# A change to a kernel

A Trainium2 kernel in raw Bass. Each change is traced through the code before it is run; then its result is given, and at the end why.

## The inputs

From the reference program:

~~~python
D_MODEL = 1024
BATCH = 1
SEQ = 256
DEPTH = 2
N_MEM = 256
XA_HEADS = 4
XA_HD = D_MODEL // XA_HEADS
W_A = D_MODEL
H_A = 8
HD_A = W_A // H_A
CONV_A = 4
C_RG = 8.0
W_B = D_MODEL // 2
POOL_WINDOWS = (2, 4, 8, 16)
G_B = len(POOL_WINDOWS)
HD_B = W_B // G_B
IN_AB = 2 * W_A + W_B
OUT_AB = W_A + W_B
CONV_C = 31
D_FF = 3 * D_MODEL
CONV_F = 3
EPS = 1e-6
N_EVEN = (DEPTH + 1) // 2
N_ODD = DEPTH // 2
DEPTH_2 = 1
HEAD_DIM = 64
BLOCK = 128
DIL_PATTERNS = ((128, 1), (512, 4), (2048, 16))
N_DIL_GROUPS = 3
DIL_HEADS_PER_GROUP = 8
DIL_HEADS = N_DIL_GROUPS * DIL_HEADS_PER_GROUP
DIL_WIDTH = DIL_HEADS * HEAD_DIM
DIL_MERGED = DIL_HEADS_PER_GROUP * HEAD_DIM
SWA_WINDOW = 128
SWA_Q_HEADS = 16
SWA_KV_HEADS = 2
SWA_Q_WIDTH = SWA_Q_HEADS * HEAD_DIM
SWA_KV_WIDTH = SWA_KV_HEADS * HEAD_DIM
IN_WIDTHS = (DIL_WIDTH, DIL_WIDTH, DIL_WIDTH, SWA_Q_WIDTH, SWA_KV_WIDTH, SWA_KV_WIDTH, D_MODEL, D_MODEL)
IN_WIDTH = sum(IN_WIDTHS)
MOE_GROUPS = 4
EXPERTS_PER_GROUP = 8
def setup_inputs(seed=0):
    out = dict(first_inputs(seed))
    for name, value in second_inputs(seed + 1).items():
        if name != "x":
            out[name + "_2"] = value
    return out
def setup_inputs(seed=0):
    import zlib
    import numpy as np
    out = dict(_drawn_inputs(seed))
    spreads = {}
    factors = {'a_gate_x_b': 8.0,
     'a_gate_a_b': 8.0,
     'c_norm': 8.501,
     'c_b_pw1': 14.597,
     'c_ln_b': 7.907,
     'c_b_pw2': 2.7,
     'xa_norm': 8.0,
     'xa_mem_norm': 6.512,
     'f_dw_b': 8.106,
     'b_group_2': 8.0,
     'b_router_2': 2.939,
     'c_dw_b': 8.0,
     'c_ln_g': 3.129}
    for name, (base, spread) in spreads.items():
        noise = np.random.default_rng([zlib.crc32(name.encode()), seed]).standard_normal(out[name].shape)
        drawn = base * np.exp(spread * noise) if base else spread * noise
        out[name] = __import__('jax').numpy.asarray(drawn.astype(out[name].dtype))
    for name, factor in factors.items():
        out[name] = (out[name] * factor).astype(out[name].dtype)
    return out
~~~

## The kernel

This version passes the check below. Parts that the changes do not touch are left out, as marked.

~~~python
from contextlib import ExitStack, contextmanager
import numpy as np
import concourse.bass as bass
from concourse import mybir
F32 = mybir.dt.float32
F32R = mybir.dt.float32r
ACT = mybir.ActivationFunctionType
ALU = mybir.AluOpType
AX = mybir.AxisListType
P = 128
T = 256
TT = T // P
D = 1024
KC = D // P
SLAB = 1024
EPS = 1e-6
NEG = -1e30
FF = 3 * D
FJ = FF // P
NE = 32
DE = 512
CAP = 64
# ... lines 23 to 31 stand in the diff
HALF = RAW // 2
RING = 32
SPLIT = 4
AHEAD = 3
SLOPES_DIL = [2.0 ** (-8.0 * (h + 1) / 24) for h in range(24)]
SLOPES_SWA = [2.0 ** (-8.0 * (h + 1) / 16) for h in range(16)]
PHASES = [("abin", 20), ("gk", 12), ("v0", 8), ("about", 12), ("q0", 8), ("wo0", 8),
          ("f0", 3 * FJ), ("pw1", 16), ("k1", 8), ("cw", CW), ("v1", 8), ("pw2", 8), ("q1", 8), ("wo1", 8),
          ("f1", 3 * FJ), ("win", 62), ("brd", 4), ("brs", 8), ("wout", 8), ("moe", EXPERT * NE)]
S0, _n = {}, 0
for _name, _k in PHASES:
    S0[_name] = _n
    _n += _k
# ... lines 45 to 51 stand in the diff
C0, _n = {}, 0
for _name, _k in COLS:
    C0[_name] = _n
    _n += _k
NCOL = _n
USES, USE0 = [], {}
def _uses(name, who):
    USE0[name] = len(USES)
# ... lines 60 to 87 left out
_uses("pw1", "v" * 16)
_uses("k1", "v" * 8)
_uses("v1", "v" * 4)
# ... lines 91 to 126 left out
def slot_of(s):
    return s % (HALF if SHORT0 <= s < SHORT1 else RAW)
# ... lines 129 to 145 left out
class At:
    def __init__(self, base, step=0, i=None):
        self.base, self.step, self.i = base, step, i
    def __add__(self, k):
        return At(self.base + k, self.step, self.i)
    def of(self, f):
        a = f(self.base)
        if self.i is None:
            return a
        return self.i * (f(self.base + self.step) - a) + a
class Program:
    def __init__(self, eng, chain):
        self.eng, self.chain, self.count, self.last, self.before = eng, chain, {}, None, []
    def done(self, ins, sem=None):
        sem = self.chain if sem is None else sem
        if self.last is not None:
            self.before = self.before[-1:] + [(self.last, self.count[self.last.name])]
        ins.then_inc(sem, 1)
        base, k = self.count.get(sem.name, (None, 0))
        self.count[sem.name] = (base, k + 1)
        self.last = sem
    def fence(self, back=0):
        if self.last is not None:
            sem, (base, k) = self.before[-back] if back else (self.last, self.count[self.last.name])
            self.eng.wait_ge(sem, k if base is None else base + k)
# ... lines 171 to 173 left out
        before = {s.name: self.count.get(s.name, (None, 0))[1] for s in raised}
# ... lines 175 to 183 left out
        self.last = last
def program(nc, stream, cols_in, konst_in, masks_in, x_in, mem_in, router_in, out):
    ctx = ExitStack()
    with ctx:
        first_free = (nc.sbuf_base + 63) // 64 * 64
        def sb(name, where, at_kb, shape, dt=F32):
            return nc.alloc_sbuf_tensor_at(name, shape, dt, offset=first_free + OFF[where] + int(at_kb * KB))
        sems = {}
        def S(name):
            if name not in sems:
                sems[name] = ctx.enter_context(nc.semaphore(name))
            return sems[name]
        raw = sb("raw", "raw", 0, [P, RAW, SLAB])
# ... lines 197 to 199 left out
        ah = sb("ah", "ah", 0, [P, KC, T], F32R)
# ... lines 201 to 203 left out
        yh = sb("yh", "yh", 0, [P, 12, T], F32R)
        yl = sb("yl", "yl", 0, [P, 12, T], F32R)
        mem = sb("mem_t", "arena", 16, [P, KC, T])
        mem1 = sb("mem_t1", "arena", 34, [P, KC, T])
# ... lines 208 to 211 left out
        q_t = sb("q_t", "arena", 0, [P, KC, T])
        sq = sb("sq", "arena", 0, [P, KC, T])
        k_t = sb("k_t", "arena", 8, [P, KC, T])
        v_m = sb("v_m", "arena", 16, [P, TT, D])
        z = sb("z", "arena", 24, [P, 20, T])
        xr = sb("xr", "arena", 0, [P, KC, T])
# ... lines 218 to 225 stand in the diff
        uf = sb("uf", "arena", 29, [P, 2, T])
        hid = sb("hid", "arena", 31, [P, 2, T])
        q2 = sb("q2", "arena", 0, [P, 20, T])
        k2 = sb("k2", "arena", 20, [P, 13, T])
        v2 = sb("v2", "arena", 33, [P, TT, 1664])
        gt = sb("gt", "mh", 0, [P, 16, T])
        sc = sb("sc", "raw", 24, [P, 2, 2, 3, 3 * P])
        pt2 = sb("pt2", "raw", 42, [P, 4, 3 * P])
        hf = sb("hf", "arena", 8, [P, KC, T])
        htok_hi = sb("h_by_token_hi", "arena", 0, [P, TT, D], F32R)
        htok_lo = sb("h_by_token_lo", "arena", 16, [P, TT, D], F32R)
        onehot = sb("onehot", "arena", 24, [P, 2, TT, 4 * CAP], F32R)
        silu = sb("silu", "arena", 28, [P, DE])
        hide = sb("hidden_e", "arena", 30, [P, DE])
        ht = sb("hidden_turned", "arena", 32, [P, DE // P, 2 * CAP])
        back = sb("slots_to_tokens", "arena", 34, [P, 2, T], F32R)
        ye_hi = sb("expert_out_hi", "arena", 36, [P, D], F32R)
        ye_lo = sb("expert_out_lo", "arena", 40, [P, D], F32R)
        zeros = sb("zeros", "arena", 44, [P, T], F32R)
        xg = sb("gathered", "ah", 0, [P, 2, KC, 4, CAP])
        dense_h = sb("dense_h", "wh", 0, [P, KC, T])
        dense_silu = sb("dense_silu", "arena", 0, [P, TT, DE])
        dense_hid = sb("dense_hidden", "arena", 4, [P, TT, DE])
        dense_turned = sb("dense_turned", "arena", 16, [P, DE // P, T])
        ring_m = sb("ring_m", "mh", 0, [P, 4, SLAB])
        ring_y = sb("ring_y", "yh", 0, [P, 6, SLAB])
        ring_w = sb("ring_w", "wh", 0, [P, 8, SLAB])
        ring_h = sb("ring_h", "arena", 8, [P, 2, SLAB])
        idle = max(HALF, S0["moe"] - SHORT1)
        ring = [raw[:, n, :] for n in range(idle, RAW)] + [ring_m[:, n, :] for n in range(4)] + \
            [raw[:, n, :] for n in range(idle)] + [ring_y[:, n, :] for n in range(6)] + \
# ... lines 257 to 269 left out
        ones = sb("ones", "tmp", 0, [P, P])
# ... lines 271 to 281 left out
        pw = [ctx.enter_context(nc.psum_tensor(f"pw{n}", [P, 512], F32)) for n in range(4)]
        acc = [ctx.enter_context(nc.psum_tensor(f"acc{n}", [P, 512], F32)) for n in range(4)]
        def acc_of(n):
            return acc[n // 2][:, (n % 2) * T:(n % 2) * T + T]
        def col(name, n=0, step=0, i=None):
            if i is None:
                return cols[:, C0[name] + n:C0[name] + n + 1]
            return cols[:, bass.ds(i * step + (C0[name] + n), 1)]
# ... lines 290 to 305 left out
        def wait_raw(eng, s):
            eng.wait_ge(raw_in[slot_of(s.base)], s.of(lambda n: 16 * fills_of(n)))
# ... lines 308 to 310 left out
        def wait_slab(eng, s):
            eng.wait_ge(slab_done, s.of(lambda n: n + 1))
# ... lines 313 to 315 left out
            n |= 1
            if n < KC - 1:
                eng.wait_ge(acc_full, (KC - 1) * ACCS[phase] + n + 1)
            else:
                wait_slab(eng, At(S0[phase] + dict(PHASES)[phase] - 1))
        def wait_new_x(eng, phase, c):
# ... lines 322 to 331 stand in the diff
            return S0["moe"] + (24 * p - 8 if p else 0)
        def moe_schedule(prog, raised, last, period):
            period(0, None)
            period(1, None)
            with prog.loop(3, raised, last) as i:
                for p in range(2, 6):
# ... lines 338 to 342 left out
        def score_bank(m, g, e):
            if m > 4:
                return pw[e]
            return acc[2 * ((g if m < 4 else 1) % 2) + e]
# ... lines 347 to 350 left out
        def keys_of(qt):
            return slice(0, P) if qt == 0 else slice(P, 3 * P)
# ... lines 353 to 358 left out
        def _(sp):
            def load(s, d=None):
# ... lines 361 to 369 left out
                src = stream[d.base] if d.i is None else \
                    stream[bass.ds(d.i * d.step + d.base, 1), :, :].rearrange("a p n -> (a p) n")
                sp.dma_start(raw[:, slot_of(b), :], src).then_inc(raw_in[slot_of(b)], 16)
# ... lines 373 to 375 left out
            early, late = S0["cw"] // RAW - 1, -(-(S0["cw"] + CW) // RAW) + 1
# ... lines 377 to 395 left out
            def load_expert(m, d):
# ... lines 397 to 403 left out
                elif RAW - idle + 4 <= n < RAW + 4:
                    wait_split(sp, At(max(s for s in range(S0["moe"]) if slot_of(s) == n - (RAW - idle) - 4)))
# ... lines 406 to 409 left out
                src = stream[d.base] if d.i is None else \
                    stream[bass.ds(d.i * d.step + d.base, 1), :, :].rearrange("a p n -> (a p) n")
                sp.dma_start(ring[n], src).then_inc(moe_in[n // 2], 16)
# ... lines 413 to 434 left out
        def _(act):
            A = Program(act, S("scalar_chain"))
            def split(s):
                if s.base >= S0["moe"] or is_conv(s.base):
                    return
                wait_raw(act, s)
                if S0["v1"] <= s.base < S0["v1"] + SPLIT:
                    wait_slab(act, s + -(SPLIT + CW))
                elif s.base >= SPLIT:
                    wait_slab(act, s + -SPLIT)
                A.done(act.activation(wh[:, s.base % SPLIT, :], raw[:, slot_of(s.base), :], ACT.Copy), w_hi)
# ... lines 446 to 476 left out
            def mem_hi(l, c):
                act.wait_ge(S("mem_normed"), KC * l + c + 1)
                src = mem1 if l else mem
                A.done(act.activation(mh[:, c, :], src[:, c, :], ACT.Copy, scale=col(f"mem_norm{l}", c)), S("m_hi"))
            def gelu(h):
                wait_emptied(act, USE0["abin"] + 12 + h)
                A.done(act.activation(z[:, h, :], z[:, h, :], ACT.Gelu_apprx_tanh), S("gate_gelu"))
            for n in range(20):
# ... lines 485 to 487 left out
                if n + 1 in TAP_AT:
                    h = TAP_AT.index(n + 1)
                    wait_emptied(act, USE0["abin"] + 4 + h)
                    A.done(act.activation(xr[:, h, :], z[:, 8 + h, :], ACT.Identity, bias=col("a_conv_b", h),
                                          scale=col("a_conv_w", h * CONV_A + CONV_A - 1)), S("xr_first"))
# ... lines 493 to 506 left out
            for n in range(4):
# ... lines 508 to 511 left out
                for h in (2 * n, 2 * n + 1):
# ... lines 513 to 518 left out
                    A.done(act.activation(t[2 + h % 2][:], pw[u % 4][:, T:2 * T], ACT.Tanh, bias=hba[:, h:h + 1],
                                          scale=0.5), empty_a)
                    A.fence()
                    A.done(act.activation(a_t[:, h, :], t[2 + h % 2][:], ACT.Exp, bias=n4sp[:, h:h + 1],
                                          scale=n4sp[:, h:h + 1]))
                    A.done(act.activation(z[:, 8 + h, :], t[2 + h % 2][:], ACT.Tanh, bias=p4sp[:, h:h + 1],
                                          scale=p4sp[:, h:h + 1]), S("gates_through"))
                    split(At(k0_slab(h) + AHEAD))
                wait_emptied(act, USE0["gk"] + 5 * n + 2)
# ... lines 528 to 542 left out
            def cross(l):
                name, n_u = f"x{l}", USE0[f"x{l}"]
                for h in range(XH + 1):
                    if h < XH:
                        for qt in range(TT):
                            r, b = 2 * h + qt, pw[(n_u + x_score(h) + qt) % 4]
                            act.wait_ge(S("cross_max"), 2 * XH * l + r + 1)
                            A.done(act.activation(prob[:, h % 2, qt, :], b[:, 0:T], ACT.Exp,
                                                  bias=nmax[:, qt:qt + 1], accum_out=den[:, qt:qt + 1]), empty_a)
                    if h >= 1:
                        for qt in range(TT):
                            k = x_turn(h - 1) + qt
                            act.wait_ge(mm_done, MM0[name] + k + 1)
                            A.done(act.activation(pt[:, (h - 1) % 2, :, qt * P:qt * P + P],
                                                  pw[(n_u + k) % 4][:, 0:T].rearrange("p (a q) -> p a q", a=TT),
                                                  ACT.Copy), empty_a)
                        k = x_turn(h - 1) + 2
                        act.wait_ge(mm_done, MM0[name] + k + 1)
                        A.done(act.activation(yh[:, 2 * h - 2:2 * h, :],
                                              pw[(n_u + k) % 4][:, :].rearrange("p (a q) -> p a q", a=2),
                                              ACT.Copy), S("cross_hi"))
            def glu(name, J):
                base = S0[name]
                def step(j, i=None):
# ... lines 567 to 576 left out
                    A.done(act.activation(yh[:, j % 4, :], hid[:, j % 2, :], ACT.Copy), S("ffn_hid_hi"))
# ... lines 578 to 596 left out
            cross(0)
            row_splits("wo0")
            squares(x, lambda c: wait_new_x(act, "wo0", c), "f_norm0")
            glu("f0", FJ)
            squares(x, lambda c: wait_new_x(act, "f0", c), "c_norm")
            def glu_tanh(c):
# ... lines 603 to 639 stand in the diff
                A.done(act.activation(sq[:, c, :], cv[:, c, :], ACT.Square), sq_ready)
            split(At(S0["v1"] + 5))
            split(At(S0["v1"] + 6))
            for c in range(KC):
                act.wait_ge(S("ln_scaled"), c + 1)
                A.done(act.activation(cv[:, c, :], cv[:, c, :], ACT.Silu, bias=col("c_ln_b", c),
                                      scale=col("c_ln_g", c)))
                A.fence()
                A.done(act.activation(yh[:, c, :], cv[:, c, :], ACT.Copy), S("ln_hi"))
                if c % 2 == 1:
                    split(At(S0["v1"] + 7 + c // 2))
# ... lines 651 to 661 left out
            def turned_out2(m, g):
# ... lines 663 to 665 left out
                for e in range(2):
                    A.done(act.activation(pt2[:, tile_no(m, g, e), :], turn_bank(m, e)[:, 0:3 * P], ACT.Copy), S("a2_pt"))
            def exps(m, qt):
                act.wait_ge(S("a2_max"), 2 * m + qt + 1)
                for e in range(2):
                    s_ap, n = sc[:, m % 2, e, 0:groups(m), keys_of(qt)], 2 * qt + e
                    A.done(act.activation(s_ap, s_ap, ACT.Exp, bias=nmax4[:, n:n + 1], accum_out=den4[:, n:n + 1]),
# ... lines 673 to 722 left out
            for j in range(4):
                act.wait_ge(S("h_turned"), j + 1)
                A.done(act.activation(htok_hi[:, j // 2, 512 * (j % 2):512 * (j % 2) + 512], pw[j][:, :], ACT.Copy,
                                      scale=rcol[:, j // 2:j // 2 + 1]), S("h_turned_hi"))
# ... lines 727 to 793 left out
        def _(pool):
            G = Program(pool, S("pool_chain"))
            def split(s):
                if s.base >= S0["moe"] or is_conv(s.base) or s.base % 2 == 0:
                    return
                pool.wait_ge(w_hi, s.of(lambda n: split_no(n) + 1))
                G.done(pool.tensor_tensor(wl[:, s.base % SPLIT, :], raw[:, slot_of(s.base), :],
                                          wh[:, s.base % SPLIT, :].bitcast(F32), ALU.subtract), w_lo_p)
# ... lines 802 to 813 left out
            for n in range(20):
# ... lines 815 to 817 left out
                if n in (7, 10, 13, 16):
                    g = (n - 7) // 3
                    wait_emptied(pool, USE0["abin"] + g)
                    src = z[:, 16 + g, :]
                    for j in range(g + 1):
                        d, dst = 1 << j, t[2 + j % 2][:]
# ... lines 824 to 826 left out
                        src = dst
                    G.fence()
                    G.done(pool.tensor_tensor(src, src, inv[:, g, :], ALU.mult))
                    G.fence()
                    G.done(pool.tensor_tensor(z[:, 16 + g, :], src, z[:, 16 + g, :], ALU.subtract), S("pooled"))
                if n in (10, 13, 16, 19):
                    g = (n - 10) // 3
                    pool.wait_ge(S("pooled_hi"), g + 1)
                    G.done(pool.tensor_tensor(yl[:, 8 + g, :], z[:, 16 + g, :], yh[:, 8 + g, :].bitcast(F32),
# ... lines 836 to 840 left out
            for n in range(KC):
# ... lines 842 to 845 left out
                for c in range(2 * n - 6, 2 * n - 4) if 3 <= n < 7 else ():
                    G.done(pool.tensor_tensor(mem1[:, c, :], mem1[:, c, :], mem_rstd[:], ALU.mult),
# ... lines 848 to 850 left out
            def glu(name, J):
                base = S0[name]
                def step(j, i=None):
# ... lines 854 to 861 left out
                    G.done(pool.tensor_tensor(yl[:, j % 4, :], hid[:, j % 2, :], yh[:, j % 4, :].bitcast(F32),
# ... lines 863 to 865 left out
                    step(j)
                with G.loop(trips, {w_lo_p: 6, S("ffn_hid_lo"): 4}, S("ffn_hid_lo")) as i:
                    for j in range(4, 8):
                        step(j, i)
                for j in range(rest, J):
                    step(j)
# ... lines 872 to 887 stand in the diff
            for n in range(6, 8 + AHEAD):
                split(At(S0["v1"] + n))
            splits(S0["pw2"], 8)
            rstd("xa1")
            splits(S0["q1"], 16)
            rstd("f1")
# ... lines 894 to 900 left out
        def _(dve):
            V = Program(dve, S("vector_chain"))
            def split(s):
                if s.base >= S0["moe"] or is_conv(s.base) or s.base % 2 == 1:
                    return
                dve.wait_ge(w_hi, s.of(lambda n: split_no(n) + 1))
                V.done(dve.tensor_tensor(wl[:, s.base % SPLIT, :], raw[:, slot_of(s.base), :],
                                         wh[:, s.base % SPLIT, :].bitcast(F32), ALU.subtract), w_lo_v)
# ... lines 909 to 911 left out
            def norm_mean(name, bank=0):
                dve.wait_ge(stat_full, NORMS[name] + 1)
                V.fence()
                V.done(dve.tensor_scalar(ms, acc[bank][:, 0:2], 1.0 / D, EPS, ALU.mult, ALU.add), ms_ready)
# ... lines 916 to 920 left out
            def norm_spread(name, dst, bank=0):
                norm_diag(name)
                norm_take(name, dst, bank)
            def norm_take(name, dst, bank=0):
                dve.wait_ge(bc_full, spread_no(name))
                V.fence()
                V.done(dve.tensor_copy(dst, acc[bank][:, T:2 * T]), rstd_b_ready)
                V.fence()
            def pair_lo_parts(pair, gain):
                for c in range(KC):
                    dve.wait_ge(pair_hi, KC * PAIRS[pair] + c + 1)
                    V.done(dve.scalar_tensor_tensor(al[:, c, :], x[:, c, :], col(gain, c),
                                                    ah[:, c, :].bitcast(F32), ALU.mult, ALU.subtract), pair_lo)
            def take_sums(phase, bias=None):
                for c in range(KC):
# ... lines 936 to 939 left out
                    if bias is None:
                        ins = dve.tensor_tensor(x[:, c, :], acc_of(c), x[:, c, :], ALU.add)
                    else:
                        ins = dve.scalar_tensor_tensor(x[:, c, :], acc_of(c), col(bias, c), x[:, c, :],
                                                       ALU.add, ALU.add)
                    V.done(ins, acc_out)
            def col_out(name, n, dst, scale=None, by=None, slab=None):
# ... lines 947 to 949 left out
                if by is None:
                    ins = dve.tensor_copy(dst, b)
                elif scale is None:
                    ins = dve.tensor_tensor(dst, b, by, ALU.mult)
                else:
                    ins = dve.scalar_tensor_tensor(dst, b, scale, by, ALU.mult, ALU.mult)
                V.done(ins, empty_v)
            dve.memset(ones[:], 1.0).then_inc(S("ones"), 1)
# ... lines 958 to 1000 left out
                    V.done(dve.tensor_scalar(hbc, cols[:, C0["c_b_pw1"] + 8:C0["c_b_pw1"] + 16], 0.5, None, ALU.mult))
                    V.done(dve.tensor_scalar(nsink, cols[:, C0["sinks"]:C0["sinks"] + 16], -1.0, None, ALU.mult),
                           S("decay"))
            def mem_lo(l, c):
                dve.wait_ge(S("m_hi"), KC * l + c + 1)
                src = mem1 if l else mem
# ... lines 1007 to 1047 left out
            def v0_out(half):
                wait_slab(dve, At(S0["v0"] + 4 * half + 3))
# ... lines 1050 to 1105 left out
            def values_out(name, half):
                wait_slab(dve, At(S0[name] + 4 * half + 3))
# ... lines 1108 to 1144 left out
            def glu(name, J):
# ... lines 1146 to 1163 left out
                def gate(j, jj, g, i):
# ... lines 1165 to 1168 left out
                    for k in range(CONV_F):
                        w = col(f"f_dw_w{l}", j * CONV_F + CONV_F - 1 - k, 4 * CONV_F, i)
                        V.fence()
                        if k == 0:
                            V.done(dve.tensor_scalar(cf[:, j % 2, :], gpad[:, j % 2, 2:T + 2], w,
                                                     col(f"f_dw_b{l}", j, 4, i), ALU.mult, ALU.add))
                        else:
                            V.done(dve.scalar_tensor_tensor(cf[:, j % 2, :], gpad[:, j % 2, 2 - k:T + 2 - k], w,
                                                            cf[:, j % 2, :], ALU.mult, ALU.add),
# ... lines 1178 to 1206 left out
                if n < 4:
                    mem_lo(1, 2 * n)
                    mem_lo(1, 2 * n + 1)
            take_sums("wo0")
            normed_pair("f0", "f0", "f_norm0")
            glu("f0", FJ)
# ... lines 1213 to 1218 stand in the diff
                if n == 2:
                    norm_spread("c", rstd_b[:])
                if 2 <= n < 18:
                    for k in ([0, 1, 2] if n == 2 else [n] if n < 16 else []):
                        c, ta, tb = k // 2, t[2 * (k // 2 % 2)][:], t[2 * (k // 2 % 2) + 1][:]
                        V.fence()
                        col_out("pw1", k, tb if k % 2 else ta, by=rstd_b[:])
                        if k % 2:
# ... lines 1227 to 1233 stand in the diff
            split(At(S0["v1"]))
            split(At(S0["v1"] + 2))
            dve.wait_ge(S("ln_mean"), 1)
            for c in range(KC):
                V.done(dve.scalar_tensor_tensor(cv[:, c, :], acc[0][:, 0:T], -1.0 / D, cv[:, c, :],
                                                ALU.mult, ALU.add), S("ln_centred"))
            split(At(S0["v1"] + 4))
            norm_mean("ln", bank=1)
            norm_spread("ln", t[0][:], bank=1)
            for c in range(KC):
                V.done(dve.tensor_tensor(cv[:, c, :], cv[:, c, :], t[0][:], ALU.mult), S("ln_scaled"))
                if c == 1:
                    values_out("v1", 0)
                if c == 3:
                    split(At(S0["v1"] + 6))
            for c in range(KC):
                dve.wait_ge(S("ln_hi"), c + 1)
                V.done(dve.tensor_tensor(yl[:, c, :], cv[:, c, :], yh[:, c, :].bitcast(F32), ALU.subtract),
                       S("ln_lo"))
                if c % 2 == 1:
                    split(At(S0["v1"] + 7 + c // 2))
            values_out("v1", 1)
            splits(S0["pw2"], 8)
            take_sums("pw2", "c_b_pw2")
# ... lines 1258 to 1268 left out
            for c in range(KC):
                V.done(dve.scalar_tensor_tensor(x[:, c, :], x[:, c, :], col("final_norm", c), rstd_b[:],
# ... lines 1271 to 1534 left out
        def _(pe):
# ... lines 1536 to 1554 left out
            def drain(u):
                for who, sem in (("v", empty_v), ("a", empty_a)):
                    if u and emptied(u - 1, who):
                        pe.wait_ge(sem, emptied(u - 1, who))
            def col_slab(s, u, hi, lo, wait_n=None, first_ready=None):
# ... lines 1560 to 1567 left out
            def col_phase(name, n, hi, lo, ready=None, hook=None, straight=None, s_off=0, u_off=0):
# ... lines 1569 to 1571 left out
                for k in range(straight):
                    if u0 + k >= 4:
                        wait_emptied(pe, u0 + k - 4)
                    col_slab(At(s0 + k), u0 + k, hi, lo, None, ready if k == 0 else None)
                    if hook:
                        hook(k)
                if n > straight:
                    with pe.Fori(0, (n - straight) // 4) as i:
                        for j in range(straight, straight + 4):
                            col_slab(At(s0 + j, 4, i), u0 + j, hi, lo, i * 4 + (v0 + j - 3))
            def row_slab(s, k, first, last):
                wait_split(pe, s)
                for n in range(KC):
                    ins = tile3(acc_of(n), s, n, yh[:, k, :], yl[:, k, :], first and n % 2 == 0, last,
                                skip_group_check=True)
                    if last and n < KC - 1:
                        ins.then_inc(acc_full, 1)
                ins.then_inc(slab_done, 1)
# ... lines 1590 to 1597 left out
            def pair_ready(pair):
                return lambda k: pe.wait_ge(pair_lo, KC * PAIRS[pair] + k + 1)
            def value_slab(s, kk, banks, hi, lo):
                wait_split(pe, s)
                slot = s.base % SPLIT
                for e in range(2):
                    k, w = 2 * kk + e, slice(e * 512, e * 512 + 512)
                    for q in range(TT):
                        dst, tk = banks[q][:, :], slice(q * P, q * P + P)
                        pe.matmul(dst, hi[:, k, tk], wh[:, slot, w], start=(k == 0), stop=False)
                        pe.matmul(dst, hi[:, k, tk], wl[:, slot, w], start=False, stop=False)
                        last = pe.matmul(dst, lo[:, k, tk], wh[:, slot, w], start=False, stop=(k == KC - 1))
                last.then_inc(slab_done, 1)
            def values(s0, u0, hi, lo, half, hook=None):
                for q in range(TT):
                    wait_emptied(pe, u0 + 2 * half + q - 4)
                for kk in range(4):
# ... lines 1615 to 1662 stand in the diff
                    norm_spread("ln", 1)
            def cross(l):
                name, n_u = f"x{l}", USE0[f"x{l}"]
                wait_emptied(pe, n_u - 1)
                for h in range(XH + 1):
                    if h < XH:
# ... lines 1669 to 1694 left out
            def h_cols(h, dc):
                return slice(h * 256 + dc * P, h * 256 + dc * P + P)
            def glu(name, J, pair, hook=None):
                base, u0 = S0[name], USE0[name]
                v0 = emptied(u0 - 1, "v")
                drain(u0)
# ... lines 1701 to 1731 left out
            pe.wait_ge(S("ones"), 1)
# ... lines 1733 to 1742 left out
            col_phase("abin", 20, ah, al, pair_ready("abin"), abin_hook, straight=8)
            for n in range(4):
                s, u = At(gate_slab(n)), USE0["gk"] + 5 * n
                wait_split(pe, s)
                for e in range(2):
# ... lines 1748 to 1750 left out
                    for g in range(2):
                        last = tile3(pw[(u + e) % 4][:, g * T:g * T + T], s, 2 * e + g, yh[:, h, :], yl[:, h, :],
# ... lines 1753 to 1756 left out
                tile3(pw[(u + 2) % 4][:, 0:T], s, 4, yh[:, 8 + n, :], yl[:, 8 + n, :], True, True) \
# ... lines 1758 to 1763 left out
            for half in range(2):
                if half:
                    for q in range(TT):
                        wait_emptied(pe, USE0["v0"] + q - 4)
                banks = [pw[(USE0["v0"] + q) % 4] if half else acc[2 + q] for q in range(TT)]
                for kk in range(4):
                    value_slab(At(S0["v0"] + 4 * half + kk), kk, banks, mh, ml)
# ... lines 1771 to 1775 left out
            def cross_layer(l):
                sq_sums(f"xa{l}")
                col_phase(f"q{l}", 8, ah, al, pair_ready(f"q{l}"), spread_hook(f"xa{l}"))
                cross(l)
                row_phase(f"wo{l}", range(8),
                          lambda k: wait_emptied(pe, USE0[f"x{l}"] + x_turn(k // 2) + 2), f"xa{l}")
                sq_sums(f"f{l}")
                glu(f"f{l}", FJ, f"f{l}", lambda: norm_spread(f"f{l}"))
            cross_layer(0)
# ... lines 1785 to 1791 stand in the diff
            cross_layer(1)
            sq_sums("final")
            norm_spread("final")
            sq_sums("mix")
            col_phase("win", 32, ah, al, pair_ready("win"), spread_hook("mix"))
            for b in range(3):
                values(S0["win"] + 32 + 4 * b, USE0["win"] + 32 + 2 * b, ah, al, 0)
            s, u = At(S0["win"] + 44), USE0["win"] + 38
            wait_emptied(pe, u - 4)
            col_slab(s, u, ah, al)
            s, u = s + 1, u + 1
            wait_split(pe, s)
            for q in range(TT):
                wait_emptied(pe, u + q - 4)
                dst, slot, tk = pw[(u + q) % 4][:, 0:P], s.base % SPLIT, slice(q * P, q * P + P)
                for k in range(KC):
                    w = slice(k * P, k * P + P)
                    pe.matmul(dst, ah[:, k, tk], wh[:, slot, w], start=(k == 0), stop=False)
                    pe.matmul(dst, ah[:, k, tk], wl[:, slot, w], start=False, stop=False)
                    last = pe.matmul(dst, al[:, k, tk], wh[:, slot, w], start=False, stop=(k == KC - 1))
            last.then_inc(slab_done, 1)
            def fill(m, k):
                for phase, n in FILLS[m][k:k + 1]:
                    if phase == "win":
# ... lines 1816 to 1819 left out
                        for k in range(KC):
                            last = tile3(pw[3][:, 0:T], s, k, ah[:, k, :], al[:, k, :], k == 0, k == KC - 1)
# ... lines 1822 to 1832 left out
            def scores(m, g):
# ... lines 1834 to 1840 left out
                for qt in range(TT):
                    for e in range(2):
                        qc, kc, half = heads_at(kind, heads_of(m)[e], g)
                        last = pe.matmul(score_bank(m, g, e)[:, keys_of(qt)], q2[half:half + 64, qc, qt * P:qt * P + P],
                                         k2[half:half + 64, kc, 0:P * (qt + 1)], start=True, stop=True,
                                         skip_group_check=True)
# ... lines 1847 to 1872 left out
            drain(USE0["win"] + 41)
# ... lines 1874 to 1945 left out
            def both(s, stationary, bank, first, last):
                wait_expert(pe, s)
                for h in range(2):
                    for e in range(2):
                        rows = slice(CAP * e, CAP * e + CAP)
                        ins = pe.matmul(pw[bank + h][rows, :], stationary(e),
                                        ring[(s.base + e - S0["moe"]) % RING][:, 512 * h:512 * h + 512], start=first, stop=last,
                                        skip_group_check=True)
                        if h == 1:
                            ins.then_inc(slab_done, 1)
            def turn(p):
# ... lines 1957 to 1975 left out
            def scatter(p, i):
# ... lines 1977 to 1979 left out
                for c in range(KC):
                    for part in (ye_hi, ye_lo):
                        last = pe.matmul(acc_of(c), part[:, c * P:c * P + P], back[:, p % 2, :],
                                         start=False, stop=(p == PAIRS_E - 1 and part is ye_lo),
                                         skip_group_check=True)
# ... lines 1985 to 2030 left out
            pe.wait_ge(S("zeros"), 1)
# ... lines 2032 to 2049 left out
            with pe.If(over > 0):
# ... lines 2051 to 2053 left out
                with pe.Fori(0, NE) as i:
                    pe.wait_ge(S("dense_in"), i * (16 * EXPERT) + 16 * EXPERT)
                    for q in range(TT):
                        for h in range(2):
                            for k in range(KC):
                                last = pe.matmul(pw[2 * q + h][:, :], dense_h[:, k, q * P:q * P + P],
                                                 raw[:, k, 512 * h:512 * h + 512], start=(k == 0), stop=(k == KC - 1))
# ... lines 2061 to 2068 left out
                    for k in range(DE // P):
                        for c in range(KC):
                            last = pe.matmul(acc_of(c), raw[:, 8 + k, c * P:c * P + P], dense_turned[:, k, :],
                                             start=False, stop=False, skip_group_check=True)
# ... lines 2073 to 2086 left out
def _channels(v):
    return np.asarray(v).reshape(-1, P).T
def _col_slabs(w):
    k, n = w.shape
    return w.reshape(k // P, P, n // P, P).transpose(2, 1, 0, 3).reshape(n // P, P, SLAB)
def _row_slabs(w):
    return w.reshape(-1, P, SLAB)
def _value_slabs(w):
    return w.reshape(4, 2, P, -1, 512).transpose(3, 0, 2, 1, 4).reshape(-1, P, SLAB)
def _glu_slabs(g, u, d, J):
    out = np.empty((3 * J, P, SLAB), np.float32)
    for j in range(J):
        out[glu_slab(0, J, "g", j)] = g[j]
# ... lines 2100 to 2118 stand in the diff
    return w.reshape(k, -1, P).transpose(2, 1, 0).reshape(P, -1)
def _layout(i):
    a = {k: np.asarray(v) for k, v in i.items()}
    w_in = a["ab_w_in"][0]
    gates = np.zeros((4, P, SLAB), np.float32)
    for n in range(4):
        for e in range(2):
# ... lines 2126 to 2128 left out
    gates_keys = np.concatenate([gates[:, None], _col_slabs(a["xa_wk"][0]).reshape(4, 2, P, SLAB)], 1)
    gates_keys = gates_keys.reshape(12, P, SLAB)
    pw1 = _col_slabs(a["c_w_pw1"][0])
    pw1 = np.stack([pw1[:8], pw1[8:]], 1).reshape(16, P, SLAB)
    w2 = a["w_in_2"][0]
    at = np.cumsum([0, 1536, 1536, 1536, 1024, 128, 128, 1024, 1024])
    qd, kd, vd, qs, ks, vs, gd, gs = (w2[:, at[n]:at[n + 1]] for n in range(8))
    qs = qs.reshape(D, 2, 8, 64).transpose(0, 2, 1, 3).reshape(D, D)
    win = [_col_slabs(qd), _col_slabs(kd), _col_slabs(qs), _value_slabs(vd), _col_slabs(ks), _col_slabs(vs),
           _col_slabs(gd), _col_slabs(gs)]
    br_swa = a["w_br_swa_2"][0].reshape(2, 8, 64, D).transpose(1, 0, 2, 3).reshape(D, D)
    about = _row_slabs(a["ab_w_out"][0])[[8, 9, 10, 11, 0, 1, 2, 3, 4, 5, 6, 7]]
    def ffn(l):
        up = _col_slabs(a["f_w_up"][l])
        return _glu_slabs(up[:FJ], up[FJ:], _row_slabs(a["f_w_down"][l]), FJ)
    both = np.concatenate([a["w_e_gate_2"][0], a["w_e_up_2"][0]], 2).reshape(NE, KC, P, SLAB)
    experts = np.concatenate([both, a["w_e_down_2"][0].reshape(NE, DE // P, P, SLAB)], 1).reshape(-1, P, SLAB)
# ... lines 2146 to 2152 stand in the diff
    assert stream.shape == (NSLAB, P, SLAB), stream.shape
    rows = np.broadcast_to
    cols = {"ab_norm": _channels(a["ab_norm"][0]), "a_conv_w": _taps(a["a_conv_w"][0]),
            "a_conv_b": _channels(a["a_conv_b"][0]), "a_gate_x_b": _channels(a["a_gate_x_b"][0]),
# ... lines 2157 to 2164 stand in the diff
            "sinks": rows(a["sinks_2"][0], (P, 16)),
            "r_bias": rows(np.concatenate([a["b_group_2"][0], a["b_router_2"][0]]), (P, 36))}
    for l in range(2):
        cols[f"xa_norm{l}"] = _channels(a["xa_norm"][l])
        cols[f"mem_norm{l}"] = _channels(a["xa_mem_norm"][l])
        cols[f"f_norm{l}"] = _channels(a["f_norm"][l])
        cols[f"f_dw_w{l}"] = _taps(a["f_dw_w"][l])
        cols[f"f_dw_b{l}"] = _channels(a["f_dw_b"][l])
    packed = np.concatenate([cols[name] for name, _ in COLS], 1)
    tok = np.arange(T)
    inv = np.stack([1.0 / np.minimum(tok + 1, w) for w in POOLS]).reshape(1, -1)
    konst = np.concatenate([np.eye(P), np.broadcast_to(inv, (P, 4 * T))], 1).astype(np.float32)
# ... lines 2177 to 2179 left out
    masks = np.empty((P, 4, 3 * P), np.float32)
    for n, ok in enumerate(kinds):
        m = np.where(ok, dist, -NEG)
        masks[:, n, :P] = m[:P, :P]
        masks[:, n, P:] = m[P:, :]
    def turned(v):
        return np.ascontiguousarray(np.asarray(v)[0].T.reshape(KC, P, T).transpose(1, 0, 2))
    router = np.concatenate([a["w_group_2"][0], a["w_router_2"][0]], 1).reshape(KC, P, 36).transpose(1, 0, 2)
    router = np.concatenate([router.reshape(P, -1), np.triu(np.ones((P, P), np.float32)),
                             np.broadcast_to(np.arange(1, CAP + 1, dtype=np.float32), (P, CAP))], 1)
    return {"stream": stream, "cols": packed, "konst": konst, "masks": masks, "x": turned(a["x"]),
            "mem": turned(a["mem"]), "router": router}
def kernel(**inputs):
# ... lines 2193 to 2196 left out
    for name, a in _layout(inputs).items():
        arrays[f"in_{name}"] = np.ascontiguousarray(a)
# ... lines 2199 to 2203 left out
~~~

## The check

Each version is built for the chip and then run in the instruction-level simulator with its race detector on. The run must end, and the outputs must be finite and agree with the reference within bounds. A version can fail by a data race, a semaphore race, a deadlock, NaN or inf, wrong values, a read of memory that it has not written, or a refusal by the build. The simulator fills memory that was never written with NaN and refuses most reads of bytes that still belong to an earlier tile.

## Change 1, to the kernel above

~~~diff
--- before.py
+++ after.py
@@ -23,9 +23,9 @@
 PAIRS_E = NE // 2
 EXPERT = 12
 CONV_A, CONV_C, CONV_F = 4, 31, 3
-CONV_TAPS = 8
-OFF_PE = 2
-CW = 4 * (KC - OFF_PE) // 2
+TURNS, STEPS = 4, 8
+CW = KC
+EARLY_C = 5
 XH = 4
 POOLS = (2, 4, 8, 16)
 RAW = 12
@@ -45,7 +45,7 @@
 NSLAB = _n
 COLS = [("ab_norm", 8), ("a_conv_w", 8 * CONV_A), ("a_conv_b", 8), ("a_gate_x_b", 8), ("a_gate_a_b", 8),
         ("a_lambda", 8), ("b_group_b", 4), ("b_scale", 4), ("c_norm", 8), ("c_b_pw1", 16),
-        ("c_dw_w", 8 * CONV_C), ("c_dw_b", 8), ("c_ln_g", 8), ("c_ln_b", 8), ("c_b_pw2", 8),
+        ("c_dw_b", 8), ("c_ln_g", 8), ("c_ln_b", 8), ("c_b_pw2", 8),
         ("xa_norm0", 8), ("xa_norm1", 8), ("mem_norm0", 8), ("mem_norm1", 8), ("f_norm0", 8), ("f_norm1", 8),
         ("f_dw_w0", FJ * CONV_F), ("f_dw_w1", FJ * CONV_F), ("f_dw_b0", FJ), ("f_dw_b1", FJ),
         ("final_norm", 8), ("g_mix", 8), ("g_ffn", 8), ("g_final", 8), ("sinks", 16), ("r_bias", 36)]
@@ -218,8 +218,9 @@
         a_t = sb("a_t", "al", 0, [P, KC, T])
         pt = sb("pt", "arena", 24, [P, 2, TT, T])
         prob = sb("prob", "arena", 28, [P, 2, TT, T])
-        hpad = sb("hpad", "arena", 24, [P, KC, T + CONV_C - 1])
-        tap = sb("tap_products", "arena", 42, [P, 4, T])
+        hpad = sb("hpad", "arena", 24, [P, KC, T + CONV_C])
+        shifted0 = sb("shifted0", "yh", 0, [P, EARLY_C, TURNS, T + CONV_C - TURNS + 1])
+        shifted1 = sb("shifted1", "ah", 0, [P, KC - EARLY_C, TURNS, T + CONV_C - TURNS + 1])
         cv = sb("cv", "arena", 34, [P, KC, T])
         gpad = sb("gpad", "arena", 24, [P, 2, T + 2])
         cf = sb("cf", "arena", 27, [P, 2, T])
@@ -322,10 +323,10 @@
             eng.wait_ge(acc_out, KC * ACCS[phase] + c + 1)
         def gather_bank(j):
             return j if j < 4 else 3 - j % 2
-        def taps_until(n):
-            return 4 * max(n - 6, 0) // 3
+        def shifted(c):
+            return shifted0[:, c, :, :] if c < EARLY_C else shifted1[:, c - EARLY_C, :, :]
         def conv_acc(c):
-            return (acc[1], acc[2], acc[3], pw[(USE0["v1"] + 3) % 4])[c % 4]
+            return acc[1 + c % 3]
         def expert_at(n):
             return n % 2, n // 2
         def gu_slab(p):
@@ -603,37 +604,29 @@
                 wait_emptied(act, USE0["pw1"] + 2 * c + 1)
                 tb = t[2 * (c % 2) + 1][:]
                 A.done(act.activation(tb, tb, ACT.Tanh, bias=hbc[:, c:c + 1], scale=0.5), S("glu_tanh"))
-            def off_taps(lo, hi):
-                for m in range(lo, hi):
-                    c, k = m % OFF_PE, m // OFF_PE
-                    w, src = col("c_dw_w", c * CONV_C + k), hpad[:, c, k:k + T]
-                    if m == 0:
-                        act.wait_ge(S("glu_out"), OFF_PE)
-                    if m - 4 >= OFF_PE:
-                        act.wait_ge(S("tap_added"), m - 4 - OFF_PE + 1)
-                    if k == 0:
-                        A.done(act.activation(cv[:, c, :], src, ACT.Identity, scale=w, bias=col("c_dw_b", c)),
-                               S("tap_product"))
-                    else:
-                        A.done(act.activation(tap[:, m % 4, :], src, ACT.Copy, scale=w), S("tap_product"))
+            def shift_out(lo, hi, dst):
+                n = T + CONV_C - TURNS + 1
+                act.wait_ge(S("glu_out"), hi)
+                for turn in range(TURNS):
+                    for b in range(P // 32):
+                        act.dma_start(dst[32 * turn:32 * turn + 32, :, b, :],
+                                      hpad[32 * b:32 * b + 32, lo:hi, turn:turn + n]).then_inc(S("shifted_in"), 16)
             for n in range(24):
                 split(At(S0["pw1"] + n + AHEAD))
                 if n % 2 == 0 and 2 <= n <= 16:
                     glu_tanh(n // 2 - 1)
-                off_taps(taps_until(n), taps_until(n + 1))
-            off_taps(taps_until(24), 37)
-            for c in range(OFF_PE, KC):
-                wait_slab(act, At(S0["cw"] + 4 * (c // 2 - OFF_PE // 2) + 3))
+                if n == 14:
+                    act.wait_ge(S("conv_padding"), 1)
+                    shift_out(0, EARLY_C, shifted0)
+                if n == 19:
+                    wait_slab(act, At(S0["pw1"] + 15))
+                    shift_out(EARLY_C, KC, shifted1)
+            for n in range(4):
+                split(At(S0["v1"] + n))
+            for c in range(KC):
+                wait_slab(act, At(S0["cw"] + c))
                 A.done(act.activation(cv[:, c, :], conv_acc(c)[:, 0:T], ACT.Identity, bias=col("c_dw_b", c)),
                        S("conv_out"))
-                if c in (OFF_PE + 1, OFF_PE + 3):
-                    off_taps(37 + 13 * (c // 2 - OFF_PE // 2), min(50 + 13 * (c // 2 - OFF_PE // 2), 62))
-                if c == KC - 5:
-                    split(At(S0["v1"]))
-                    split(At(S0["v1"] + 1))
-                if c == KC - 3:
-                    split(At(S0["v1"] + 2))
-                    split(At(S0["v1"] + 3))
             split(At(S0["v1"] + 4))
             for c in range(KC):
                 act.wait_ge(S("ln_centred"), c + 1)
@@ -872,16 +865,8 @@
                 splits(base + 3 * J - 2, 2)
             glu("f0", FJ)
             rstd("c")
-            def off_taps(lo, hi):
-                for m in range(max(lo, OFF_PE), hi):
-                    c = m % OFF_PE
-                    pool.wait_ge(S("tap_product"), m + 1)
-                    G.fence(OFF_PE - 1)
-                    G.done(pool.tensor_tensor(cv[:, c, :], cv[:, c, :], tap[:, m % 4, :], ALU.add), S("tap_added"))
             for n in range(24):
                 split(At(S0["pw1"] + n + AHEAD))
-                off_taps(taps_until(n), taps_until(n + 1))
-            off_taps(taps_until(24), OFF_PE * CONV_C)
             for n in range(6):
                 split(At(S0["v1"] + n))
             rstd("ln")
@@ -1213,6 +1198,7 @@
             take_sums("f0")
             normed_pair("c", "pw1", "c_norm")
             V.fence()
+            V.done(dve.memset(hpad[:, :, T + CONV_C - 1:], 0.0))
             V.done(dve.memset(hpad[:, :, 0:CONV_C - 1], 0.0), S("conv_padding"))
             for n in range(24):
                 split(At(S0["pw1"] + n + AHEAD))
@@ -1227,7 +1213,7 @@
                             dve.wait_ge(S("glu_tanh"), c + 1)
                             V.done(dve.tensor_scalar(tb, tb, 0.5, 0.5, ALU.mult, ALU.add))
                             V.fence()
-                            V.done(dve.scalar_tensor_tensor(hpad[:, c, CONV_C - 1:], ta, col("c_b_pw1", c), tb,
+                            V.done(dve.scalar_tensor_tensor(hpad[:, c, CONV_C - 1:T + CONV_C - 1], ta, col("c_b_pw1", c), tb,
                                                             ALU.add, ALU.mult), S("glu_out"))
                 if n >= 16:
                     col_out("k1", n - 16, k_t[:, n - 16, :])
@@ -1615,48 +1601,34 @@
                     value_slab(At(s0 + 4 * half + kk), kk, [pw[(u0 + 2 * half + q) % 4] for q in range(TT)], hi, lo)
                     if hook:
                         hook(kk)
-            def conv(hook):
-                drain(USE0["v1"])
+            def ln_mean(c):
+                pe.wait_ge(S("conv_out"), c + 1)
+                last = pe.matmul(acc[0][:, 0:T], ones[:], cv[:, c, :], start=(c == 0), stop=(c == KC - 1))
+                if c == KC - 1:
+                    last.then_inc(S("ln_mean"), 1)
+            def conv():
                 pe.wait_ge(acc_out, KC * ACCS["pw2"])
                 pe.wait_ge(rstd_b_ready, NORMS["c"] + 1)
-                for n in range(CW):
-                    s, pair = At(S0["cw"] + n), OFF_PE // 2 + n // 4
-                    if n % 4 == 0:
-                        pe.wait_ge(S("conv_padding"), 1)
-                        pe.wait_ge(S("glu_out"), 2 * pair + 2)
-                        if n >= 8:
-                            pe.wait_ge(S("conv_out"), 2 * (n // 4) - 2)
+                for c in range(KC):
+                    s = At(S0["cw"] + c)
+                    if c in (0, EARLY_C):
+                        pe.wait_ge(S("shifted_in"), 16 * TURNS * P // 32 * (1 if c == 0 else 2))
+                    if c >= 3:
+                        pe.wait_ge(S("conv_out"), c - 2)
                     wait_raw(pe, s)
-                    for j in range(min(CONV_TAPS, CONV_C - CONV_TAPS * (n % 4))):
-                        k = CONV_TAPS * (n % 4) + j
-                        for c in (2 * pair, 2 * pair + 1):
-                            for half in range(2):
-                                src = slice(64 * half, 64 * half + 64)
-                                to = 64 * (half ^ c % 2)
-                                w = 2 * j * 64 + 64 * (c % 2)
-                                ins = pe.matmul(conv_acc(c)[to:to + 64, 0:T], raw[src, slot_of(s.base), w:w + 64],
-                                                hpad[src, c, k:k + T], start=(k == 0), stop=(k == CONV_C - 1),
-                                                skip_group_check=True)
+                    for j in range(STEPS):
+                        for b in range(P // 32):
+                            w = (j * 4 + b) * 32
+                            ins = pe.matmul(conv_acc(c)[32 * b:32 * b + 32, 0:T], raw[:, slot_of(s.base), w:w + 32],
+                                            shifted(c)[:, b, TURNS * j:TURNS * j + T], start=(j == 0),
+                                            stop=(j == STEPS - 1), skip_group_check=True)
                     ins.then_inc(slab_done, 1)
-                    hook(n)
-            def ln_mean(c):
-                if c < OFF_PE:
-                    pe.wait_ge(S("tap_added"), OFF_PE * (CONV_C - 2) + c + 1)
-                else:
-                    pe.wait_ge(S("conv_out"), c - OFF_PE + 1)
-                last = pe.matmul(acc[0][:, 0:T], ones[:], cv[:, c, :], start=(c == OFF_PE), stop=(c == (OFF_PE - 1) % KC))
-                if c == (OFF_PE - 1) % KC:
-                    last.then_inc(S("ln_mean"), 1)
-            def mean_hook(n):
-                if n % 4 == 0 and n:
-                    ln_mean(OFF_PE + n // 2 - 2)
-                    ln_mean(OFF_PE + n // 2 - 1)
+                    if c >= 2:
+                        ln_mean(c - 2)
             def ln_hook(kk):
                 if kk == 0:
                     ln_mean(KC - 2)
                     ln_mean(KC - 1)
-                    for c in range(OFF_PE):
-                        ln_mean(c)
                 if kk == 2:
                     sq_sums("ln", 1)
                 if kk == 3:
@@ -1785,7 +1757,7 @@
             sq_sums("c")
             col_phase("pw1", 16, ah, al, pair_ready("pw1"), spread_hook("c"))
             col_phase("k1", 8, mh, ml, lambda k: pe.wait_ge(S("m_lo"), KC + k + 1))
-            conv(mean_hook)
+            conv()
             values(S0["v1"], USE0["v1"], mh, ml, 0, ln_hook)
             values(S0["v1"], USE0["v1"], mh, ml, 1)
             row_phase("pw2", range(8), lambda k: pe.wait_ge(S("ln_lo"), k + 1), "ln")
@@ -2100,19 +2072,13 @@
         out[glu_slab(0, J, "u", j)] = u[j]
         out[glu_slab(0, J, "d", j)] = d[j]
     return out
-def _swapped(v):
-    v = v.copy()
-    for c in range(OFF_PE + 1, KC, 2):
-        v[c * P:c * P + P] = np.concatenate([v[c * P + 64:c * P + P], v[c * P:c * P + 64]])
-    return v
 def _conv_slabs(w):
-    out = np.zeros((CW, P, 2 * CONV_TAPS, 64), np.float32)
-    p = np.arange(P)
-    for n in range(CW):
-        for j in range(min(CONV_TAPS, CONV_C - CONV_TAPS * (n % 4))):
-            for e in range(2):
-                c = OFF_PE + 2 * (n // 4) + e
-                out[n, p, 2 * j + e, p % 64] = w[CONV_TAPS * (n % 4) + j, c * P:c * P + P]
+    out = np.zeros((CW, TURNS, 32, STEPS, P // 32, 32), np.float32)
+    i = np.arange(32)
+    for c in range(CW):
+        for k in range(CONV_C):
+            for b in range(P // 32):
+                out[c, k % TURNS, i, k // TURNS, b, i] = w[k, c * P + 32 * b + i]
     return out.reshape(CW, P, SLAB)
 def _taps(w):
     k = w.shape[0]
@@ -2146,7 +2112,7 @@
     parts = [_col_slabs(np.concatenate([w_in[:, 2 * D:], w_in[:, D:2 * D], w_in[:, :D]], 1)), gates_keys,
              _value_slabs(a["xa_wv"][0]), about,
              _col_slabs(a["xa_wq"][0]), _row_slabs(a["xa_wo"][0]), ffn(0), pw1, _col_slabs(a["xa_wk"][1]),
-             _conv_slabs(a["c_dw_w"][0]), _value_slabs(a["xa_wv"][1]), _row_slabs(_swapped(a["c_w_pw2"][0])), _col_slabs(a["xa_wq"][1]),
+             _conv_slabs(a["c_dw_w"][0]), _value_slabs(a["xa_wv"][1]), _row_slabs(a["c_w_pw2"][0]), _col_slabs(a["xa_wq"][1]),
              _row_slabs(a["xa_wo"][1]), ffn(1), *win, _row_slabs(a["w_br_dil_2"][0]), _row_slabs(br_swa),
              _row_slabs(a["w_out_2"][0]), experts]
     stream = np.concatenate(parts)
@@ -2157,8 +2123,8 @@
             "a_gate_a_b": _channels(a["a_gate_a_b"][0]), "a_lambda": _channels(a["a_lambda"][0]),
             "b_group_b": _channels(a["b_group_b"][0]), "b_scale": _channels(a["b_scale"][0]),
             "c_norm": _channels(a["c_norm"][0]), "c_b_pw1": _channels(a["c_b_pw1"][0]),
-            "c_dw_w": _taps(a["c_dw_w"][0]), "c_dw_b": _channels(_swapped(a["c_dw_b"][0])),
-            "c_ln_g": _channels(_swapped(a["c_ln_g"][0])), "c_ln_b": _channels(_swapped(a["c_ln_b"][0])),
+            "c_dw_b": _channels(a["c_dw_b"][0]),
+            "c_ln_g": _channels(a["c_ln_g"][0]), "c_ln_b": _channels(a["c_ln_b"][0]),
             "c_b_pw2": _channels(a["c_b_pw2"][0]),
             "final_norm": _channels(a["final_norm"]), "g_mix": _channels(a["g_mix_2"][0]),
             "g_ffn": _channels(a["g_ffn_2"][0]), "g_final": _channels(a["g_final_2"]),
~~~

### Trace

1. The hunks in order.
 - Constants: `TURNS, STEPS = 4, 8`, `CW = KC` (12 to 8), `EARLY_C = 5`. `c_dw_w` leaves the columns.
 - `hpad` grows to `T + CONV_C` = 287 columns and `tap` goes. `shifted0` lies at `yh`, `shifted1` at `ah`.
 - `conv_acc` becomes `acc[1 + c % 3]`.
 - Scalar: `off_taps` goes. `shift_out` issues DMAs on `shifted_in` at n = 14 and n = 19. Four v1 splits precede the `conv_out` loop.
 - Pool: its `off_taps` goes.
 - Vector: one more memset, and the `glu_out` write is bounded.
 - Tensor: `conv()` is rewritten, the `drain` goes, and `ln_mean` runs in channel order.
 - Host: `_conv_slabs` is new and `_swapped` goes.

2. Space. `hpad` is 8 × 287 × 4 = 9184 bytes from arena 24 KiB, ending below `cv` at 34. `shifted0` is 5 × 4 × 284 × 4 = 22720 bytes. `ring_y` places 6 × 4096 = 24576 bytes at the same base, so that extent covers it. `shifted1` is 3 × 4 × 284 × 4 = 13632 bytes, and `xg` places 16384 bytes at `ah`. Both fit.

3. Do indices and weights agree? Turn 3 reads `hpad` columns 3 to 286, exactly the last. Partition 32·turn+i of block b holds channel 32b+i shifted by turn. The matmul reads from column 4j, so it sees `hpad[.., 4j+turn+t]`. The host stores tap k at turn k % 4, step k // 4, block b, diagonal i, and the kernel slices at `(j * 4 + b) * 32`. First: k = 0 is turn 0, j = 0. Middle: k = 14 is turn 2, j = 3. Last: k = 30 is turn 2, j = 7. Turn 3 of j = 7 has zero weight but reads up to column 286. The new memset `hpad[:, :, T + CONV_C - 1:]` writes that column, so no NaN enters by zero times NaN. Values agree, and dropping every `_swapped` together is consistent.

4. Is column 286 covered by `conv_padding`? The memset precedes the signalling memset on the vector engine, whose queue is strict FIFO. The later `glu_out` wait stands behind both as well. No missing writer is found.

5. Operands: K = 128, M = 32, with output at partitions 0, 32, 64, 96. The Trainium skill's TensorE page lets an output start at 32j as its column tile. Its PSUM page makes a first matmul clear bits per bank × quadrant, so the four b starts leave each other intact.

6. Do the shift DMAs overwrite live bytes? Group one waits for `glu_out` ≥ 5. Each such value follows pw1 slabs, which the tensor engine issues after the f0 matmuls that read `yh` and `yl`. Group two also waits for slab `pw1 + 15`, the last reader of `ah` and `al`. Vector writes to channels 5 to 7 do not touch channels 0 to 4 that group one reads. Later `ln_hi` writes to `yh` follow all eight `conv_out`s and so the conv matmuls.

7. Can those waits hang? Channel 4 needs k = 9 at vector trip 9 and `glu_tanh` 5 at scalar trip 10, before 14. Channel 7 needs scalar trip 16, before 19. Slab `pw1 + 15` is below `pw1 + 18`, which trip 19's split already needs. No cycle appears here.

8. PSUM reuse: c = 3 returns to `acc[1]` and waits for `conv_out` ≥ 1; c = 7 returns to `acc[2]` and waits for ≥ 5, which is channel 4. `ln_mean(0)` opens `acc[0]` at c = 2, after `acc_out` and `rstd_b_ready` released it. `sq_sums("ln", 1)` comes after `ln_mean(6)`, so channel 6 has left `acc[1]`. The removed `drain` protected the `pw` bank that conv no longer uses, and `values` waits for its own banks.

9. Split slots: `v1 + n` waits for slab `v1 + n - 12` = `k1 + 4 + n`, the same slot modulo 4. With n = 0..3 these are the last k1 slabs, none of them depending on `conv_out`. Loader lines are partly left out; the printed bounds use `CW`.

10. Does `shifted_in` identify its group? Each `shift_out` issues 4 × 4 = 16 DMAs of +16, so 256 per group and 512 in all. At c = 0 the tensor engine executes `pe.wait_ge(S("shifted_in"), 16 * TURNS * P // 32 * 1)`, that is ≥ 256. At c = 5 it waits for 512. The second value is the full total and is sound.

11. Is group two held until group one has landed? Between scalar trips 14 and 19 the waits are on splits, `pw1` drains, `glu_out` 8 and slab `pw1 + 15`. None is on `shifted_in`, and none follows from a wait on it, since the only waiter is `conv()`. Group two is moreover issued before the tensor engine can reach the c = 0 wait: k1's last slabs need splits at scalar trip 20 (`pw1 + 23` = `k1 + 7`), after the trip-19 DMAs. Thus all 32 DMAs are issued by the time that wait is reached.

12. Could one queue order the completions? The Trainium skill's DMA page says completion is not FIFO per issuing engine, and warns that two in-flight DMAs sharing a semaphore can fill each other's count. Example: 15 of the 16 DMA engines finish all 16 DMAs of group one and give 240, and 16 of their early increments for group two give 16. The count is 256 while the last engine is still writing its part of `shifted0`. The c = 0 matmuls then read it. The wait is one that different increments can meet.

13. Weighing: shapes, values, padding, banks and buffer lifetimes close. The ≥ 256 wait does not. It gives an ambiguous semaphore threshold first, and a read race on `shifted0` as its consequence. In simulated time group one may well land early, but no wait orders it. The forecast is that the race detector reports the semaphore; the remaining doubt is whether it distinguishes DMAs of one queue.

Verdict before the run: it fails with a semaphore race (chance of passing: 22 in 100).

### Result

The version failed with a semaphore race.

~~~text
SemaphoreRace: PE (I-10459) waits for semaphore $188 shifted_in >= 256, which can be met by Activation (I-2551) (incremented it to 16), Activation (I-2552) (incremented it to 32), Activation (I-2553) (incremented it to 48), Activation (I-2554) (incremented it to 64), Activation (I-2555) (incremented it to 80), Activation (I-2556) (incremented it to 96), Activation (I-2557) (incremented it to 112), Activation (I-2558) (incremented it to 128), Activation (I-2559) (incremented it to 144), Activation (I-2560) (incremented it to 160), Activation (I-2561) (incremented it to 176), Activation (I-2562) (incremented it to 192), Activation (I-2563) (incremented it to 208), Activation (I-2564) (incremented it to 224), Activation (I-2565) (incremented it to 240), Activation (I-2566) (incremented it to 256) and also by Activation (I-2586) (incremented it to 272), Activation (I-2587) (incremented it to
~~~

## Trying a fix

Step 12 found it: the message's `shifted_in >= 256` on PE is the c = 0 wait, I-2551 to I-2566 are group one's 16 DMAs, and I-2586 onwards, where the message is cut, group two's. Each group needs its own semaphore, waited for at its full 256.

~~~diff
--- before.py
+++ after.py
@@ -611,5 +611,5 @@
                     for b in range(P // 32):
                         act.dma_start(dst[32 * turn:32 * turn + 32, :, b, :],
-                                      hpad[32 * b:32 * b + 32, lo:hi, turn:turn + n]).then_inc(S("shifted_in"), 16)
+                                      hpad[32 * b:32 * b + 32, lo:hi, turn:turn + n]).then_inc(S(f"shifted_in{lo}"), 16)
             for n in range(24):
                 split(At(S0["pw1"] + n + AHEAD))
@@ -1613,5 +1613,5 @@
                     s = At(S0["cw"] + c)
                     if c in (0, EARLY_C):
-                        pe.wait_ge(S("shifted_in"), 16 * TURNS * P // 32 * (1 if c == 0 else 2))
+                        pe.wait_ge(S(f"shifted_in{c}"), 16 * TURNS * P // 32)
                     if c >= 3:
                         pe.wait_ge(S("conv_out"), c - 2)
~~~

`shift_out` gets `lo` = 0 or `EARLY_C`, the same two values of c at which the tensor engine waits, so the names pair up. Each semaphore receives 16 increments of 16, and 256 is its full total, which no other DMA can fill. One more semaphore is taken. The larger doubt is a second fault behind the first, likely in left-out loader lines now that `CW` is 8; buffer lifetimes and banks in the printed lines close. Chance of passing: 77 in 100.

The patched version passed the check.

The run confirms the cure: each wait of 256 is now the full total of one group's semaphore, and no second fault showed behind it. The doubt about left-out loader lines with `CW` at 8 was a guess, and the check met no fault there. The patch adds no wait between the groups, so they may still be in flight together, at the price of one semaphore. Separate semaphores are not the only cure: a wait for 512 at c = 0, or a wait for 256 on the scalar engine before it issues group two, would also close the fault.

## Why change 1 failed

The deciding rule has its ground on the Trainium skill's page on DMA bandwidth and descriptors: completion is not FIFO per issuing engine, and two DMAs in flight on one semaphore can fill each other's count. Before the change no DMA stood between `hpad` and the conv matmuls, which read it directly behind `glu_out`.

A run on a chip could give wrong values: the page reports stale reads observed on trn2 from this pattern, and here the early matmuls could read unfinished parts of `shifted0`. This kernel on a chip: not run.

The trace in hindsight. The forecast was right. Steps 10 to 12 decided it, and they hold.

The result settles the doubt in step 13 whether the detector distinguishes DMAs of one queue: it does. The read race on `shifted0` is a consequence of the same fault, and no race was reported for the patched version. Step 9 leaves part of the loader unseen.

To carry over. When a change issues a second batch of DMAs on a semaphore whose waiter wants only the first batch's total, check that a wait for the first batch's full count orders the second batch's issue. Queue order on one issuing engine does not do that. Where no wait does, give each batch its own semaphore or wait for the total of both.
